# A change to a kernel

A Trainium2 kernel in raw Bass. Each change is traced through the code before it is run; then its result is given, and at the end why.

## The inputs

From the reference program:

~~~python
D_MODEL = 1024
BATCH = 1
SEQ = 2048
DEPTH = 1
GDN_HEADS = 4
GDN_DK = 128
GDN_DV = 128
CONV_K = 4
CHUNK = 64
ATTN_HEADS = 8
ATTN_DH = 64
DILATED_PAIRS = ((128, 1), (512, 4), (2048, 16))
QBLK = 128
NUM_BUCKETS = 32
REL_MAX_DIST = 2048
N_GROUPS = 4
EXPERTS_PER_GROUP = 8
N_EXPERTS = N_GROUPS * EXPERTS_PER_GROUP
TOP_K = 2
D_EXPERT = 256
MOE_BLK = 128
EPS = 1e-6
NEG_INF = -1e30
GDN_QK_W = GDN_HEADS * GDN_DK
GDN_V_W = GDN_HEADS * GDN_DV
ATTN_W = ATTN_HEADS * ATTN_DH
MIX_W = GDN_V_W + ATTN_W
GDN_CONV_W = 2 * GDN_QK_W + GDN_V_W
IN_COLS = GDN_CONV_W + GDN_V_W + 2 * GDN_HEADS + 3 * ATTN_W
kernel_name = "hybrid_gdn_dilated_attn_hmoe_block"
_drawn_inputs = setup_inputs
def setup_inputs(seed: int = 0) -> dict:
    key = jax.random.key(seed)
    ks = jax.random.split(key, 22)
    f32 = jnp.float32
    D = D_MODEL
    def nrm(k, shape, scale):
        return jax.random.normal(k, shape, f32) * scale
    dt = jnp.exp(jax.random.uniform(ks[8], (DEPTH, GDN_HEADS), f32, math.log(1e-3), math.log(1e-1)))
    return {
        "x": nrm(ks[0], (BATCH, SEQ, D), 1.0),
        "c": nrm(ks[1], (BATCH, D), 1.0),
        "w_ada": nrm(ks[2], (DEPTH, D, 6 * D), 0.5 * D ** -0.5),
        "b_ada": nrm(ks[3], (DEPTH, 6 * D), 0.02),
        "norm_mix": 1.0 + nrm(ks[4], (DEPTH, D), 0.02),
        "w_in": nrm(ks[5], (DEPTH, D, IN_COLS), D ** -0.5),
        "w_conv": nrm(ks[6], (DEPTH, CONV_K, GDN_CONV_W), CONV_K ** -0.5),
        "a_log": jnp.log(jax.random.uniform(ks[7], (DEPTH, GDN_HEADS), f32, 1.0, 16.0)),
        "dt_bias": dt + jnp.log(-jnp.expm1(-dt)),
        "gdn_norm": 1.0 + nrm(ks[9], (DEPTH, GDN_DV), 0.02),
        "attn_norm": 1.0 + nrm(ks[10], (DEPTH, ATTN_W), 0.02),
        "w_out": nrm(ks[11], (DEPTH, MIX_W, D), MIX_W ** -0.5),
        "rel_bias": nrm(ks[12], (NUM_BUCKETS, ATTN_HEADS), 0.5),
        "norm_ffn": 1.0 + nrm(ks[13], (DEPTH, D), 0.02),
        "w_router_group": nrm(ks[14], (DEPTH, D, N_GROUPS), D ** -0.5),
        "w_router_expert": nrm(ks[15], (DEPTH, D, N_EXPERTS), D ** -0.5),
        "w_gate": nrm(ks[16], (DEPTH, N_EXPERTS, D, D_EXPERT), D ** -0.5),
        "w_up": nrm(ks[17], (DEPTH, N_EXPERTS, D, D_EXPERT), D ** -0.5),
        "w_down": nrm(ks[18], (DEPTH, N_EXPERTS, D_EXPERT, D), D_EXPERT ** -0.5),
        "norm_final": 1.0 + nrm(ks[19], (D,), 0.02),
    }
def setup_inputs(seed=0):
    import zlib
    import numpy as np
    out = dict(_drawn_inputs(seed))
    spreads = {}
    factors = {'norm_mix': 3.374,
     'gdn_norm': 4.375,
     'attn_norm': 3.958,
     'norm_ffn': 2.683,
     'norm_final': 2.801}
    for name, (base, spread) in spreads.items():
        noise = np.random.default_rng([zlib.crc32(name.encode()), seed]).standard_normal(out[name].shape)
        drawn = base * np.exp(spread * noise) if base else spread * noise
        out[name] = __import__('jax').numpy.asarray(drawn.astype(out[name].dtype))
    for name, factor in factors.items():
        out[name] = (out[name] * factor).astype(out[name].dtype)
    return out
~~~

## The kernel

This version passes the check below. Parts that the changes do not touch are left out, as marked.

~~~python
import concourse.bass as bass
from concourse import mybir
from contextlib import ExitStack, contextmanager
F32 = mybir.dt.float32
I32 = mybir.dt.int32
U32 = mybir.dt.uint32
ALU = mybir.AluOpType
ACT = mybir.ActivationFunctionType
AX = mybir.AxisListType
P = 128
T = 2048
NT = T // P
D = 1024
# ... lines 14 to 17 left out
GH = 4
GW = GH * P
CONV = 4
NCONV = 3 * GH
AH = 8
DH = 64
AW = AH * DH
# ... lines 25 to 27 left out
NE = 32
NG = 4
EG = NE // NG
# ... lines 31 to 79 left out
class Chain:
    def __init__(self, eng, sem):
        self.eng, self.sem, self.base, self.n = eng, sem, 0, 0
    def __call__(self, ins):
        self.n += 1
        ins.then_inc(self.sem, 1)
        self.eng.wait_ge(self.sem, self.base + self.n)
    @contextmanager
    def loop(self, times, per):
        start, self.n = self.base + self.n, 0
        with self.eng.Fori(0, times) as i:
            self.base = i * per + start
            yield i
            assert self.n == per, (self.n, per)
        self.base, self.n = start + times * per, 0
class Signal:
    def __init__(self, sem, step, credit):
        self.inc, self.step, self.credit = (sem, step), step, credit
    def n(self, n):
        return self.inc[0], n * self.step + self.credit * self.step
class Room:
# ... lines 101 to 114 left out
    def sig(self, name, step=1, credit=1):
        s = Signal(self.plain(name), step, credit)
        self.all.append(s)
        return s
    def sigs(self, name, n=2, step=1, credit=1):
        return [self.sig(f"{name}{k}", step, credit) for k in range(n)]
# ... lines 121 to 130 left out
def adaln(nc, m, a):
    N = 6 * D // BANK // 2
    with Room(nc, "ada") as R:
# ... lines 134 to 140 left out
        eps = R.sb("eps", [P, 1])
        ssq = R.sb("ssq", [P, NT])
        std = R.sb("std", [P, NT])
        c_in, small_in = R.sig("c_in", 16), R.sig("small_in", 16)
        cb_ready, eps_set, std_ready = R.sig("cb_ready"), R.sig("eps_set"), R.sig("std_ready")
# ... lines 146 to 149 left out
        ps = m.ps
        with R.block() as block:
            @block.sync
            def _(sp):
# ... lines 154 to 157 left out
                with sp.Fori(0, N) as i:
# ... lines 159 to 164 left out
            def _(pe):
                pe.wait_ge(*cb_ready.n(1))
                with pe.Fori(0, N) as i:
# ... lines 168 to 174 left out
            def _(dve):
                link = Chain(dve, dve_self)
                nc.vector.memset(eps[:, :], EPS).then_inc(*eps_set.inc)
                dve.wait_ge(*c_in.n(1))
                nc.vector.tensor_copy(cb[:, :, :], ct[:, :].unsqueeze(2).to_broadcast([P, KD, P])).then_inc(*cb_ready.inc)
                with dve.Fori(0, N) as i:
# ... lines 181 to 189 left out
                dve.wait_ge(*std_ready.n(1))
                link(nc.vector.reciprocal(m.rstd[:, :], std[:, :]))
            @block.scalar
            def _(act):
                act.wait_ge(*eps_set.n(1))
                with act.Fori(0, NT // 2) as i:
# ... lines 196 to 198 left out
                    for b in range(2):
                        act.wait_ge(*x_in[b].n(i + 1))
                        nc.scalar.activation(junk[:, b, :], xb[:, b, :], ACT.Square, accum_out=ssq[:, bass.ds(2 * i + b, 1)]).then_inc(*x_used[b].inc)
                for b in range(2):
                    act.wait_ge(*x_used[b].n(NT // 2))
                nc.scalar.activation(std[:, :], ssq[:, :], ACT.Sqrt, bias=eps[:, :], scale=1.0 / D).then_inc(*std_ready.inc)
def project_tokens(nc, m, a):
    with Room(nc, "pt") as R:
# ... lines 207 to 212 left out
        w_in = R.sig("w_in", 16)
# ... lines 214 to 218 left out
        ps = m.ps
        gain, shift = m.mod[:, D:2 * D], m.mod[:, 0:D]
        with R.block() as block:
            @block.sync
            def _(sp):
                sp.dma_start(wt[:, :, :], a["w_tok"]).then_inc(*w_in.inc)
                with sp.Fori(0, NT // 2) as i:
# ... lines 226 to 229 left out
            def _(dve):
                def make_h(i, b):
                    dve.wait_ge(*x_in[b].n(i + 1))
                    dve.wait_ge(*tr_done[b].n(i))
                    nc.vector.scalar_tensor_tensor(h[:, b, :], xb[:, b, :], m.rstd[:, bass.ds(2 * i + b, 1)], gain, ALU.mult, ALU.mult).then_inc(*xg_ready[b].inc)
# ... lines 235 to 249 left out
                with dve.Fori(0, NT // 2 - 1) as i:
# ... lines 251 to 255 left out
            def _(pe):
# ... lines 257 to 259 left out
                with pe.Fori(0, NT // 2) as i:
# ... lines 261 to 274 left out
            def _(act):
                with act.Fori(0, NT // 2) as i:
# ... lines 277 to 292 left out
def project_channels(nc, m, a):
    HIST = CONV - 1
    with Room(nc, "pc") as R:
# ... lines 296 to 301 left out
        eps = R.sb("eps", [P, 1])
        small_in, zeroed = R.sig("small_in", 16), R.sig("zeroed")
# ... lines 304 to 306 left out
        ss_done, std_ready, ready, out = R.sigs("ss_done"), R.sigs("std_ready"), R.sigs("ready"), R.sigs("out", 2, 16)
        dve_self = R.plain("dve_self")
        ps = m.ps
        RUNS = ((0, GH, True, True), (GH, GH // 2, True, False), (NCONV // 2, AW // P, False, False))
        with R.block() as block:
            @block.sync
            def _(sp):
# ... lines 314 to 318 left out
                def store(i, conv):
                    for b in range(2):
                        if conv:
                            sp.wait_ge(*ready[b].n(i + 1))
                        else:
                            for g in range(4):
                                sp.wait_ge(*mm_read[g].n(2 * i + b + 1))
                        sp.dma_start(one(m.ch_d, 2 * i + b), cv[:, b, :]).then_inc(*out[b].inc)
                load(0)
                for first, n, conv, norm in RUNS:
                    with sp.Fori(first, first + n - (not conv)) as i:
                        load(i + 1)
                        store(i, conv)
                store(m.NCH // 2 - 1, False)
# ... lines 333 to 335 left out
            def _(pe):
                def norms(i, b):
                    pe.wait_ge(*sq_ready[b].n(i + 1))
                    pe.wait_ge(*std_ready[1 - b].n(i + b))
# ... lines 340 to 349 left out
                for first, n, conv, norm in RUNS:
                    if norm:
                        chunk(first, 0)
                        chunk(first, 1)
                        norms(first, 0)
                    with pe.Fori(first + norm, first + n) as i:
                        chunk(i, 0)
                        if norm:
                            norms(i - 1, 1)
                        chunk(i, 1)
                        if norm:
                            norms(i, 0)
                    if norm:
                        norms(first + n - 1, 1)
            @block.scalar
            def _(act):
                act.wait_ge(*zeroed.n(2))
                for first, n, conv, norm in RUNS:
                    with act.Fori(first, first + n) as i:
                        for b in range(2):
# ... lines 370 to 378 left out
                            if conv:
                                act.wait_ge(*cv_ready[b].n(i + 1))
                                nc.scalar.activation(cv[:, b, :], cv[:, b, :], ACT.Silu).then_inc(*(silu_ready if norm else ready)[b].inc)
                            if norm:
                                act.wait_ge(*silu_ready[b].n(i + 1))
                                act.wait_ge(*ss_done[1 - b].n(i + b))
                                nc.scalar.activation(sq[:, 0, :], cv[:, b, :], ACT.Square).then_inc(*sq_ready[b].inc)
                                act.wait_ge(*ss_done[b].n(i + 1))
                                act.wait_ge(*ready[1 - b].n(i + b))
                                nc.scalar.activation(rs[:, 0, :], ps[:, 4:8, :].rearrange("p g n -> p (g n)"), ACT.Sqrt, bias=eps[:, :]).then_inc(*std_ready[b].inc)
            @block.vector
            def _(dve):
                link = Chain(dve, dve_self)
                link(nc.vector.memset(eps[:, :], EPS))
# ... lines 393 to 395 left out
                for first, n, conv, norm in RUNS:
                    if not conv:
                        break
                    with link.loop(n, 2 * (3 + norm)) as j:
                        i = j + first
                        for b in range(2):
# ... lines 402 to 405 left out
                            for s in range(1, CONV):
                                ins = nc.vector.scalar_tensor_tensor(cv[:, b, :], pre[:, b, s:s + T], wc[:, bass.ds((2 * i + b) * CONV + s, 1)], cv[:, b, :], ALU.mult, ALU.add)
                                if s < CONV - 1:
                                    link(ins)
                            ins.then_inc(*cv_ready[b].inc)
                            if norm:
                                dve.wait_ge(*std_ready[b].n(i + 1))
                                link(nc.vector.reciprocal(rs[:, 0, :], rs[:, 0, :]))
                                nc.vector.tensor_tensor(cv[:, b, :], cv[:, b, :], rs[:, 0, :], ALU.mult).then_inc(*ready[b].inc)
def deltanet_gates(nc, m, a):
    N = NT * GH
    with Room(nc, "gg") as R:
# ... lines 418 to 421 left out
        small_in = R.sig("small_in", 16)
        y_ready, act_self, dve_self = R.sig("y_ready"), R.plain("act_self"), R.plain("dve_self")
        sp_ready, g_ready, sums_done, eg_ready, act_done = R.sig("sp_ready"), R.sig("g_ready"), R.sig("sums_done"), R.sig("eg_ready"), R.sig("act_done")
        diff_ready = R.sig("diff_ready")
        ps = m.ps
        ba = m.ba[:, :].rearrange("p (t n) -> p t n", n=8)
        last = ps[:, 1, 0:N]
        with R.block() as block:
# ... lines 430 to 434 left out
            def _(dve):
                link = Chain(dve, dve_self)
                dve.wait_ge(*small_in.n(2))
                nc.vector.tensor_tensor(y[:, :, :], ba[:, :, GH:8], dtb[:, :].unsqueeze(1).to_broadcast([P, NT, GH]), ALU.add).then_inc(*y_ready.inc)
                dve.wait_ge(*sp_ready.n(1))
                link(nc.vector.scalar_tensor_tensor(y[:, :, :], y[:, :, :], 0.0, t[:, 1, :, :], ALU.max, ALU.add))
                nc.vector.scalar_tensor_tensor(m.g[:, :, :], y[:, :, :], -1.0, al[:, :].unsqueeze(1).to_broadcast([P, NT, GH]), ALU.mult, ALU.mult).then_inc(*g_ready.inc)
# ... lines 442 to 447 left out
            def _(act):
# ... lines 449 to 453 left out
                link(nc.scalar.activation(t[:, 0, :, :], t[:, 0, :, :], ACT.Exp, scale=-1.0))
                nc.scalar.activation(t[:, 1, :, :], t[:, 0, :, :], ACT.Ln, bias=1.0).then_inc(*sp_ready.inc)
# ... lines 456 to 465 left out
def deltanet(nc, m, a):
    LEV = 7
    with Room(nc, "gd") as R:
# ... lines 469 to 476 left out
        r, u, o, o2 = pair("r"), pair("u"), pair("o"), pair("o2")
        st = R.sb("st", [P, 2, GH])
        state = R.sb("state", [P, GW])
        gain = R.sb("gain", [P, P])
        eps = R.sb("eps", [P, 1])
        ps = m.ps
        S = R.sigs
        gain_in = R.sig("gain_in", 16)
        state_set = R.sig("state_set")
        qkv_in, z_in = S("qkv_in", 2, 16), S("z_in", 2, 16)
        gu_ready, rows_done, dd_ready, dec_ready = S("gu_ready"), S("rows_done"), S("dd_ready"), S("dec_ready")
        erow_ready, qg_ready = S("erow_ready"), S("qg_ready")
        kk_done, kq_done, n_ready, aqk_ready = S("kk_done"), S("kq_done"), S("n_ready"), S("aqk_ready")
        kt_done, vt_done, kg_ready, vb_ready = S("kt_done"), S("vt_done"), S("kg_ready"), S("vb_ready")
        nt_done, nt_ready = S("nt_done"), S("nt_ready")
        d_ready, dt_ready = S("d_ready"), S("dt_ready")
# ... lines 493 to 499 stand in the diff
            return m.cst[:, col:col + P].unsqueeze(1).to_broadcast([P, GH, P])
        def h4(ap):
            return ap.rearrange("p (h n) -> p h n", h=GH)
        def hs(h):
            return slice(h * P, (h + 1) * P)
        with R.block() as block:
# ... lines 506 to 537 stand in the diff
                    for h in range(GH):
                        last = nc.tensor.matmul(ps[:, bank, hs(h)], lhs(h), rhs(h), start=True, stop=True)
                    last.then_inc(*done.inc)
                def q(b, h):
                    return qkv[:, b, h, :]
                def k(b, h):
                    return qkv[:, b, GH + h, :]
                pe.wait_ge(*state_set.n(1))
                with pe.Fori(0, NT // 2) as i:
                    for b in range(2):
                        B = 4 * b
                        pe.wait_ge(*gu_ready[b].n(i + 1))
                        pe.wait_ge(*o_ready[b].n(i))
                        nc.tensor.matmul(ps[:, B, :], m.ones, gu[:, b, :], start=True, stop=True).then_inc(*rows_done[b].inc)
# ... lines 552 to 555 left out
                        for h in range(GH):
                            last = nc.tensor.transpose(ps[:, B + 3, hs(h)], k(b, h), m.ident)
                        last.then_inc(*kt_done[b].inc)
                    for b in range(2):
                        B = 4 * b
                        pe.wait_ge(*n_ready[b].n(i + 1))
                        for h in range(GH):
                            last = nc.tensor.transpose(ps[:, B + 1, hs(h)], yy[:, b, hs(h)], m.ident)
                        last.then_inc(*nt_done[b].inc)
                        pe.wait_ge(*kg_ready[b].n(i + 1))
                        for h in range(GH):
                            last = nc.tensor.transpose(ps[:, B + 3, hs(h)], qkv[:, b, 2 * GH + h, :], m.ident)
                        last.then_inc(*vt_done[b].inc)
                    for l in range(1, LEV):
                        for b in range(2):
                            B = 4 * b
# ... lines 572 to 577 left out
                            heads(B, lambda h: nt[:, b, hs(h)], lambda h: dd[:, b, hs(h)], y_done[b])
                        for b in range(2):
                            B = 4 * b
                            pe.wait_ge(*y_ready[b].n((LEV - 1) * i + l))
                            pe.wait_ge(*dt_ready[b].n(LEV * i + l))
                            if l < LEV - 1:
                                heads(B + 1, lambda h: dt[:, b, hs(h)], lambda h: yy[:, b, hs(h)], zz_done[b])
                            heads(B + 2, lambda h: yy[:, b, hs(h)], lambda h: dt[:, b, hs(h)], zt_done[b])
                    for b in range(2):
                        B = 4 * b
                        pe.wait_ge(*s_ready[1 - b].n(i + b))
                        heads(B + 1, lambda h: k(b, h), lambda h: state[:, hs(h)], ks_done[b])
                        pe.wait_ge(*r_ready[b].n(i + 1))
                        pe.wait_ge(*dt_ready[b].n(LEV * i + LEV))
                        heads(B + 2, lambda h: dt[:, b, hs(h)], lambda h: r[:, b, hs(h)], u_done[b])
                        pe.wait_ge(*u_ready[b].n(i + 1))
                        pe.wait_ge(*qg_ready[b].n(i + 1))
                        heads(B + 3, lambda h: kg[:, b, hs(h)], lambda h: u[:, b, hs(h)], ds_done[b])
                        for h in range(GH):
                            nc.tensor.matmul(ps[:, B, hs(h)], qg[:, b, hs(h)], state[:, hs(h)], start=True, stop=False)
                            last = nc.tensor.matmul(ps[:, B, hs(h)], d2[:, b, hs(h)], u[:, b, hs(h)], start=False, stop=True)
                        last.then_inc(*o_done[b].inc)
            @block.scalar
            def _(act):
                with act.Fori(0, NT // 2) as i:
                    for b in range(2):
                        B = 4 * b
# ... lines 605 to 608 left out
                        nc.scalar.activation(d1[:, b, :], d1[:, b, :], ACT.Exp, scale=-1.0).then_inc(*dec_ready[b].inc)
# ... lines 610 to 612 left out
                        for h in range(GH):
                            ins = nc.scalar.activation(kg[:, b, hs(h)], ps[:, B + 3, hs(h)], ACT.Copy, scale=m.kdec[:, bass.ds((2 * i + b) * GH + h, 1)])
                        ins.then_inc(*kg_ready[b].inc)
                    for b in range(2):
                        B = 4 * b
                        act.wait_ge(*nt_done[b].n(i + 1))
                        nc.scalar.copy(nt[:, b, :], ps[:, B + 1, :]).then_inc(*nt_ready[b].inc)
                        act.wait_ge(*vt_done[b].n(i + 1))
                        for h in range(GH):
                            ins = nc.scalar.activation(vb[:, b, hs(h)], ps[:, B + 3, hs(h)], ACT.Copy, scale=m.beta[:, bass.ds((2 * i + b) * GH + h, 1)])
                        ins.then_inc(*vb_ready[b].inc)
                    for b in range(2):
                        B = 4 * b
                        act.wait_ge(*u_done[b].n(i + 1))
# ... lines 627 to 642 stand in the diff
                        B = 4 * b
                        dve.wait_ge(*rows_done[b].n(i + 1))
                        dve.wait_ge(*aqk_ready[b].n(i))
                        dve.wait_ge(*o_done[b].n(i))
                        for h in range(GH):
                            nc.vector.scalar_tensor_tensor(d1[:, b, hs(h)], ps[:, B, hs(h)], per_head(m.gsum, h), m.cst[:, C_PS:C_PS + P], ALU.subtract, ALU.add)
                            ins = nc.vector.scalar_tensor_tensor(d2[:, b, hs(h)], ps[:, B, hs(h)], per_head(m.gsum, h), m.cst[:, C_NI:C_NI + P], ALU.subtract, ALU.add)
                        ins.then_inc(*dd_ready[b].inc)
                    for b in range(2):
                        B = 4 * b
                        dve.wait_ge(*dec_ready[b].n(2 * i + 1))
                        dve.wait_ge(*kk_done[b].n(i + 1))
                        for h in range(GH):
                            ins = nc.vector.scalar_tensor_tensor(yy[:, b, hs(h)], ps[:, B + 1, hs(h)], per_head(m.beta, h), d1[:, b, hs(h)], ALU.mult, ALU.mult)
                        ins.then_inc(*n_ready[b].inc)
                        dve.wait_ge(*dec_ready[b].n(2 * i + 2))
                        dve.wait_ge(*kq_done[b].n(i + 1))
                        nc.vector.tensor_tensor(d2[:, b, :], d2[:, b, :], ps[:, B + 2, :], ALU.mult).then_inc(*aqk_ready[b].inc)
                    for b in range(2):
                        dve.wait_ge(*n_ready[b].n(i + 1))
                        link(nc.vector.tensor_tensor(h4(dd[:, b, :]), h4(yy[:, b, :]), c4(C_L), ALU.mult))
                        nc.vector.tensor_tensor(h4(dd[:, b, :]), ID4, h4(dd[:, b, :]), ALU.subtract).then_inc(*d_ready[b].inc)
                        dve.wait_ge(*nt_ready[b].n(i + 1))
                        link(nc.vector.tensor_tensor(h4(dt[:, b, :]), h4(nt[:, b, :]), c4(C_L1T), ALU.mult))
                        nc.vector.tensor_tensor(h4(dt[:, b, :]), ID4, h4(dt[:, b, :]), ALU.subtract).then_inc(*dt_ready[b].inc)
                    for l in range(1, LEV):
                        for b in range(2):
                            B = 4 * b
                            dve.wait_ge(*y_done[b].n((LEV - 1) * i + l))
                            nc.vector.tensor_tensor(h4(yy[:, b, :]), ps[:, B, :].rearrange("p (h n) -> p h n", h=GH), c4(C_L + l * P), ALU.mult).then_inc(*y_ready[b].inc)
                        for b in range(2):
                            B = 4 * b
                            if l < LEV - 1:
                                dve.wait_ge(*zz_done[b].n((LEV - 2) * i + l))
                                dve.wait_ge(*d_ready[b].n((LEV - 1) * i + l))
                                nc.vector.tensor_tensor(dd[:, b, :], dd[:, b, :], ps[:, B + 1, :], ALU.subtract).then_inc(*d_ready[b].inc)
                            dve.wait_ge(*zt_done[b].n((LEV - 1) * i + l))
                            dve.wait_ge(*dt_ready[b].n(LEV * i + l))
                            nc.vector.tensor_tensor(dt[:, b, :], dt[:, b, :], ps[:, B + 2, :], ALU.subtract).then_inc(*dt_ready[b].inc)
                    for b in range(2):
                        B = 4 * b
                        dve.wait_ge(*ks_done[b].n(i + 1))
                        dve.wait_ge(*vb_ready[b].n(i + 1))
                        for h in range(GH):
                            ins = nc.vector.scalar_tensor_tensor(r[:, b, hs(h)], ps[:, B + 1, hs(h)], per_head(m.nbe, h), vb[:, b, hs(h)], ALU.mult, ALU.add)
                        ins.then_inc(*r_ready[b].inc)
                        dve.wait_ge(*ds_done[b].n(i + 1))
                        dve.wait_ge(*o_done[b].n(i + 1))
# ... lines 691 to 705 stand in the diff
        rel = R.sb("rel", [NE, AH])
        hot = R.sb("hot", [NE, NB * BIAS_W])
        off = R.sb("off", [AH, NB * BIAS_W])
        rows = R.sb("rows", [AH, NB * BIAS_W])
        flip = R.sb("flip", [P, NB, AH, 2 * P])
        small_in, rows_out, flip_in = R.sig("small_in", 16), R.sig("rows_out", 16), R.sig("flip_in", 16)
        rows_done, rows_ready, done, read = R.sig("rows_done"), R.sig("rows_ready"), R.sig("done"), R.sig("read")
        ps = m.ps
        with R.block() as block:
            @block.sync
            def _(sp):
                sp.dma_start(rel[:, :], a["rel_bias"]).then_inc(*small_in.inc)
                sp.dma_start(hot[:, :], a["bucket_one"]).then_inc(*small_in.inc)
                sp.dma_start(off[:, :], a["bucket_off"]).then_inc(*small_in.inc)
                sp.wait_ge(*rows_ready.n(NB))
# ... lines 721 to 737 left out
            def _(dve):
# ... lines 739 to 742 left out
                for n in range(NB):
                    dve.wait_ge(*done.n(n + 1))
                    nc.vector.tensor_copy(m.bias[:, n, :, :].rearrange("p h k -> p (h k)"), ps[:, 4:8, :].rearrange("p b n -> p (b n)")).then_inc(*read.inc)
def attention(nc, m, a):
# ... lines 747 to 755 left out
    def units(eng):
        prev = None
        for run in RUNS:
# ... lines 759 to 762 left out
            if times > 1:
                with eng.Fori(0, times - 1) as i:
# ... lines 765 to 775 left out
    def place(unit):
        (_, branch, _, _, first), i, j = unit
        return branch, BR[branch][0], first(i, j)
    with Room(nc, "at") as R:
# ... lines 780 to 787 left out
        ps = m.ps
        qk_in = R.sig("qk_in", 16)
        v_in, out = R.sigs("v_in", 2, 16), R.sigs("out", 2, 16)
        q_ready, k_ready, o_ready = R.sigs("q_ready"), R.sigs("k_ready"), R.sigs("o_ready")
        s_done, s_read, max_ready, p_ready = R.sigs("s_done", credit=3), R.sigs("s_read"), R.sigs("max_ready"), R.sigs("p_ready")
        pt_done, pt_ready, pv_done = R.sigs("pt_done", credit=2), R.sigs("pt_ready"), R.sigs("pv_done", credit=3)
        with R.block() as block:
            @block.sync
            def _(sp):
                sp.dma_start(qk[:, :, :], m.ch_d[NCONV:m.NCH, :, :].rearrange("c p n -> p c n")).then_inc(*qk_in.inc)
                for unit, prev in units(sp):
                    if unit:
                        b, n, n2 = numbers(unit)
                        branch, dil, first = place(unit)
                        sp.wait_ge(*pv_done[1].n(n2 - 2))
                        if first_key(unit) == 0:
                            src = bass.AP(m.v_d.tensor, (first - P * dil) * AW, [[dil * AW, P], [P * dil * AW, 2], [1, AW]])
                            sp.dma_start(v[:, b, :, :], src).then_inc(*v_in[b].inc)
                        else:
                            src = bass.AP(m.v_d.tensor, first * AW, [[dil * AW, P], [1, AW]])
                            sp.dma_start(v[:, b, 1, :], src).then_inc(*v_in[b].inc)
                    if prev:
                        b, n, n2 = numbers(prev)
                        branch, dil, first = place(prev)
                        OW = AW + 2 * AH
                        sp.wait_ge(*o_ready[b].n(n + 1))
                        dst = bass.AP(m.o_d.tensor, branch * T * OW + first * OW, [[dil * OW, P], [1, OW]])
# ... lines 815 to 818 left out
            def _(pool):
                pool.wait_ge(*qk_in.n(1))
                for unit, prev in units(pool):
                    if unit:
                        b, n, n2 = numbers(unit)
                        lo = first_key(unit)
                        branch, dil, first = place(unit)
                        pool.wait_ge(*s_done[1].n(n2 - 2))
                        nc.gpsimd.tensor_copy(qb[:, b, :, :], qk[:, 0:STEPS, bass.DynSlice(first, P, step=dil)]).then_inc(*q_ready[b].inc)
                        nc.gpsimd.tensor_copy(kb[:, b, :, lo:], qk[:, STEPS:, bass.DynSlice(first - (P - lo) * dil, 2 * P - lo, step=dil)]).then_inc(*k_ready[b].inc)
            @block.tensor
            def _(pe):
# ... lines 831 to 850 left out
                def sums(unit, s):
                    b, n, n2 = numbers(unit)
                    e, c = s % 2, n2 + s // 2
                    if s == 0:
                        pe.wait_ge(*v_in[b].n(n + 1))
                        pe.wait_ge(*o_ready[b].n(n))
# ... lines 857 to 876 left out
            def _(dve):
                for unit, prev in units(dve):
                    if unit:
                        b, n, n2 = numbers(unit)
                        lo = first_key(unit)
                        for s in range(STEPS):
# ... lines 883 to 885 left out
                            nc.vector.scalar_tensor_tensor(p[:, s, :, lo:], ps[:, 2 * e:2 * e + 2, lo:2 * P], DH ** -0.5, m.bias[:, unit[0][1], 2 * s:2 * s + 2, lo:], ALU.mult, ALU.add).then_inc(*s_read[e].inc)
                            dve.wait_ge(*s_read[e].n(c + 1))
                            nc.vector.tensor_reduce(low[:, b, 2 * s:2 * s + 2], p[:, s, :, lo:], AX.X, ALU.max, negate=True).then_inc(*max_ready[e].inc)
                    if prev:
# ... lines 890 to 894 left out
                        nc.vector.tensor_copy(o[:, b, 0:AW], ps[:, 6 + b, :]).then_inc(*o_ready[b].inc)
            @block.scalar
            def _(act):
# ... lines 898 to 903 left out
                for unit, prev in units(act):
                    for s in range(STEPS):
# ... lines 906 to 909 left out
                        if unit:
# ... lines 911 to 913 left out
                            for h in range(2):
                                at = 2 * s + h
                                ins = nc.scalar.activation(p[:, s, h, lo:], p[:, s, h, lo:], ACT.Exp, bias=low[:, b, at:at + 1], accum_out=low[:, b, at + AH:at + AH + 1])
                            ins.then_inc(*p_ready[e].inc)
def steps(eng, last):
    pairs = (last - 1) // 2
    yield 0, 0, 0
    with eng.Fori(0, pairs) as i:
# ... lines 922 to 931 left out
def mix_out(nc, m, a):
    OW = AW + 2 * AH
    with Room(nc, "mo") as R:
        w = R.sb("w", [P, KD, D])
        wr = R.sb("wr", [P, KD, NG + NE])
        gain = R.sb("gain", [P, AW])
        eps = R.sb("eps", [P, 1])
# ... lines 939 to 951 left out
        ps = m.ps
        S = R.sigs
        w_in, eps_set = R.sig("w_in", 16), R.sig("eps_set")
        tile_in = S("tile_in", 2, 16)
        diff_ready, exp_ready, sum_ready, sq_ready, y_ready = S("diff_ready"), S("exp_ready"), S("sum_ready"), S("sq_ready"), S("y_ready")
        yt_done, yt_ready, w_done = S("yt_done"), S("yt_ready"), S("w_done")
        x2_ready, xsq_ready, h_ready = S("x2_ready"), S("xsq_ready"), S("h_ready")
        x2_out, h_out = S("x2_out", 2, 16), S("h_out", 2, 16)
        ht_done, ht_ready, lg_done, lg_ready = S("ht_done"), S("ht_ready"), S("lg_done"), S("lg_ready")
        dve_self, act_self = R.plain("dve_self"), R.plain("act_self")
        gate, gain2, shift2 = m.mod[:, 2 * D:3 * D], m.mod[:, 4 * D:5 * D], m.mod[:, 3 * D:4 * D]
        with R.block() as block:
            @block.sync
            def _(sp):
                sp.dma_start(gain[:, :], row_bc(a["attn_norm"], AW)).then_inc(*w_in.inc)
                sp.dma_start(w[:, :, :], a["w_out"]).then_inc(*w_in.inc)
                sp.dma_start(wr[:, :, :], a["w_router"]).then_inc(*w_in.inc)
                with sp.Fori(0, NT // 2) as i:
# ... lines 970 to 1011 left out
            def _(dve):
                link = Chain(dve, dve_self)
                nc.vector.memset(eps[:, :], EPS).then_inc(*eps_set.inc)
                dve.wait_ge(*w_in.n(3))
                def put_together(b, q):
# ... lines 1017 to 1020 left out
                    nc.vector.tensor_tensor(wt[:, b, :, :], lo[:, b, :].unsqueeze(1).to_broadcast([P, NB, AH]), low, ALU.subtract).then_inc(*diff_ready[b].inc)
                    dve.wait_ge(*exp_ready[b].n(q + 1))
                    link(nc.vector.tensor_tensor(ws[:, b, :, :], wt[:, b, :, :], o[:, b, :, AW + AH:OW], ALU.mult))
                    link(nc.vector.tensor_reduce(den[:, b, :], ws[:, b, :, :].rearrange("p n h -> p h n"), AX.X, ALU.add))
                    link(nc.vector.reciprocal(den[:, b, :], den[:, b, :]))
                    link(nc.vector.tensor_tensor(wt[:, b, :, :], wt[:, b, :, :], den[:, b, :].unsqueeze(1).to_broadcast([P, NB, AH]), ALU.mult))
                    for n in range(NB):
                        on = o[:, b, n, 0:AW].rearrange("p (h d) -> p h d", h=AH)
                        ins = nc.vector.tensor_tensor(on, on, wt[:, b, n, :].unsqueeze(2).to_broadcast([P, AH, DH]), ALU.mult)
                    link(ins)
# ... lines 1031 to 1033 left out
                    link(nc.vector.reciprocal(ss[:, b, 0:1], ss[:, b, 0:1]))
                    nc.vector.scalar_tensor_tensor(y[:, b, GW:2 * GW], o[:, b, 0, 0:AW], ss[:, b, 0:1], gain[:, :], ALU.mult, ALU.mult).then_inc(*y_ready[b].inc)
                def residual(b, q):
# ... lines 1037 to 1041 left out
                    link(nc.vector.reciprocal(ss[:, b, 1:2], ss[:, b, 1:2]))
# ... lines 1043 to 1050 left out
                with link.loop(NT // 2 - 1, 2 * (PT + RS)) as i:
# ... lines 1052 to 1057 left out
            def _(act):
# ... lines 1059 to 1061 left out
                def put_together(b, q):
# ... lines 1063 to 1065 left out
                    link(nc.scalar.activation(junk[:, 0:AW], o[:, b, 0, 0:AW], ACT.Square, accum_out=ss[:, b, 0:1]))
                    nc.scalar.activation(ss[:, b, 0:1], ss[:, b, 0:1], ACT.Sqrt, bias=eps[:, :], scale=1.0 / AW).then_inc(*sq_ready[b].inc)
# ... lines 1068 to 1076 left out
                def residual(t, b, q):
                    act.wait_ge(*x2_ready[b].n(q + 1))
                    link(nc.scalar.activation(junk[:, :], x2[:, b, :], ACT.Square, accum_out=ss[:, b, 1:2]))
                    nc.scalar.activation(ss[:, b, 1:2], ss[:, b, 1:2], ACT.Sqrt, bias=eps[:, :], scale=1.0 / D).then_inc(*xsq_ready[b].inc)
# ... lines 1081 to 1086 left out
                with link.loop(NT // 2 - 1, 4) as i:
# ... lines 1088 to 1100 left out
def route(nc, m, a):
    LW = NG + NE
    BIG = 64.0
    with Room(nc, "ro") as R:
# ... lines 1105 to 1126 left out
        first = R.sb("first", [P, NE + 1])
# ... lines 1128 to 1134 left out
        ps = m.ps
        dve_self = R.plain("dve_self")
        gsub_ready, gexp_ready, esub_ready, eexp_ready = R.sig("gsub_ready"), R.sig("gexp_ready"), R.sig("esub_ready"), R.sig("eexp_ready")
        both_ready, ranks_done, zero_set, zero_out, pos_ready = R.sig("both_ready"), R.sig("ranks_done"), R.sig("zero_set"), R.sig("zero_out", 16), R.sig("pos_ready")
        tok_out, tok_in = R.plain("tok_out"), R.sig("tok_in", 16)
        tok_all = R.sig("tok_all")
        lg = m.lg[:, :].rearrange("p (t n) -> p t n", n=LW)
        gl = lg[:, :, 0:NG]
        def over(ap, n):
            return ap.unsqueeze(2).to_broadcast([P, ap.shape[1], n])
        def iota(n):
            return m.cst[:, C_IOTA:C_IOTA + n].unsqueeze(1).to_broadcast([P, NT, n])
        with R.block() as block:
# ... lines 1148 to 1155 left out
            def _(dve):
                link = Chain(dve, dve_self)
                V = nc.vector
                def first_of(one_hot, values, top, n):
# ... lines 1160 to 1162 left out
                    link(V.tensor_reduce(idx[:, :], one_hot, AX.X, ALU.min))
# ... lines 1164 to 1166 left out
                link(V.tensor_reduce(gm[:, :], gl, AX.X, ALU.max))
# ... lines 1168 to 1170 left out
                link(V.tensor_reduce(gs[:, :], eg[:, :, :], AX.X, ALU.add))
                link(V.tensor_scalar(gone[:, :, :], gone[:, :, :], -NEG, NEG, ALU.mult, ALU.add))
                for g in range(NG):
                    ins = V.tensor_tensor(el[:, :, g * EG:(g + 1) * EG], lg[:, :, NG + g * EG:NG + (g + 1) * EG], gone[:, :, g:g + 1].to_broadcast([P, NT, EG]), ALU.add)
                link(ins)
                for n in range(2):
                    link(V.tensor_reduce(mx[:, n, :], el[:, :, :], AX.X, ALU.max))
# ... lines 1178 to 1184 left out
                link(V.reciprocal(m.gate[:, 0, :], gs[:, :]))
# ... lines 1186 to 1190 left out
                link(V.tensor_scalar(pad[:, :], carry[:, NT, :], float(P - 1), None, ALU.add))
# ... lines 1192 to 1197 left out
                link(V.tensor_tensor(el[:, :, :], el[:, :, :], pad[:, :].unsqueeze(1).to_broadcast([P, NT, NE]), ALU.add))
# ... lines 1199 to 1262 left out
def experts(nc, m, a):
    with Room(nc, "ex") as R:
# ... lines 1265 to 1274 left out
        ps = m.ps
        S = R.sigs
# ... lines 1277 to 1430 left out
def finish(nc, m, a):
    with Room(nc, "fi") as R:
# ... lines 1433 to 1435 left out
        gain = R.sb("gain", [P, D])
# ... lines 1437 to 1439 left out
        eps = R.sb("eps", [P, 1])
        S = R.sigs
        gain_in, eps_set = R.sig("gain_in", 16), R.sig("eps_set")
        x_in, yg_in, seen = S("x_in", 2, 16), [R.plain("yg_in0"), R.plain("yg_in1")], R.plain("seen")
        idx_ready, scaled, sum_ready, sq_ready, o_ready, out = S("idx_ready"), S("scaled"), S("sum_ready"), S("sq_ready"), S("o_ready"), S("out", 2, 16)
# ... lines 1445 to 1447 left out
        with R.block() as block:
            @block.sync
            def _(sp):
                sp.dma_start(gain[:, :], row_bc(a["norm_final"], D)).then_inc(*gain_in.inc)
# ... lines 1452 to 1468 left out
            def _(act):
                link = Chain(act, act_self)
                act.wait_ge(*eps_set.n(1))
                with link.loop(N, 2) as i:
                    for b in range(2):
                        act.wait_ge(yg_in[b], i * 32 + 32)
                        nc.scalar.activation(yg[:, b, 0, :], yg[:, b, 0, :], ACT.Copy, scale=m.gate[:, 0, bass.ds(2 * i + b, 1)]).then_inc(*scaled[b].inc)
                    for b in range(2):
                        act.wait_ge(*sum_ready[b].n(i + 1))
                        link(nc.scalar.activation(junk[:, :], o[:, b, :], ACT.Square, accum_out=ss[:, b:b + 1]))
                        nc.scalar.activation(ss[:, b:b + 1], ss[:, b:b + 1], ACT.Sqrt, bias=eps[:, :], scale=1.0 / D).then_inc(*sq_ready[b].inc)
                    for b in range(2):
                        act.wait_ge(*o_ready[b].n(i + 1))
# ... lines 1482 to 1485 left out
            def _(dve):
                link = Chain(dve, dve_self)
                V = nc.vector
                V.memset(eps[:, :], EPS).then_inc(*eps_set.inc)
# ... lines 1490 to 1492 left out
                def pair(i, ahead):
# ... lines 1494 to 1503 left out
                    for b in range(2):
                        dve.wait_ge(*sq_ready[b].n(i + 1))
                        link(V.reciprocal(ss[:, b:b + 1], ss[:, b:b + 1]))
                        V.scalar_tensor_tensor(o[:, b, :], o[:, b, :], ss[:, b:b + 1], gain[:, :], ALU.mult, ALU.mult).then_inc(*o_ready[b].inc)
# ... lines 1508 to 1515 left out
    with nc.sbuf_tensor("bias", [P, NB, AH, 2 * P], F32) as m.bias:
# ... lines 1517 to 1543 left out
        m.ps = ctx.enter_context(nc.psum_tensor("ps", [P, 8, BANK], F32))
# ... lines 1545 to 1598 left out
~~~

## The check

Each version is built for the chip and then run in the instruction-level simulator with its race detector on. The run must end, and the outputs must be finite and agree with the reference within bounds. A version can fail by a data race, a semaphore race, a deadlock, NaN or inf, wrong values, a read of memory that it has not written, or a refusal by the build. The simulator fills memory that was never written with NaN and refuses most reads of bytes that still belong to an earlier tile.

## Change 1, to the kernel above

~~~diff
--- before.py
+++ after.py
@@ -493,7 +493,7 @@
         y_done, y_ready, zz_done, zt_done = S("y_done"), S("y_ready"), S("zz_done"), S("zt_done")
         ks_done, r_ready, u_done, u_ready = S("ks_done"), S("r_ready"), S("u_done"), S("u_ready")
         o_done, ds_done, s_ready, o_ready = S("o_done"), S("ds_done"), S("s_ready"), S("o_ready")
-        osq_ready, std_ready, y_out_ready, out = S("osq_ready"), S("std_ready"), S("y_out_ready"), S("out", 2, 16)
+        osq_ready, std_ready, y_out_ready, out = S("osq_ready"), R.sig("std_ready"), S("y_out_ready"), S("out", 2, 16)
         dve_self, pool_self = R.plain("dve_self"), R.plain("pool_self")
         ID4 = m.ident.unsqueeze(1).to_broadcast([P, GH, P])
         def c4(col):
@@ -506,32 +506,59 @@
             @block.sync
             def _(sp):
                 sp.dma_start(gain[:, :], row_bc(a["gdn_norm"], P)).then_inc(*gain_in.inc)
-                with sp.Fori(0, NT // 2) as i:
+                def load_qkv(i):
                     for b in range(2):
                         sp.wait_ge(*qg_ready[b].n(i))
                         sp.wait_ge(*ks_done[b].n(i))
                         src = m.ch_d[0:NCONV, :, bass.ds((2 * i + b) * P, P)].rearrange("c p n -> p c n")
                         sp.dma_start(qkv[:, b, :, :], src).then_inc(*qkv_in[b].inc)
+                def load_z(i):
+                    for b in range(2):
                         sp.wait_ge(*y_out_ready[b].n(i))
                         sp.dma_start(z[:, b, :], one(m.z_d, 2 * i + b)).then_inc(*z_in[b].inc)
+                def store(i):
                     for b in range(2):
                         sp.wait_ge(*y_out_ready[b].n(i + 1))
                         sp.dma_start(one(m.y_d, 2 * i + b), o[:, b, :]).then_inc(*out[b].inc)
+                load_qkv(0)
+                load_z(0)
+                with sp.Fori(0, NT // 2 - 1) as i:
+                    load_qkv(i + 1)
+                    store(i)
+                    load_z(i + 1)
+                store(NT // 2 - 1)
                 for b in range(2):
                     sp.wait_ge(*out[b].n(NT // 2))
             @block.gpsimd
             def _(pool):
                 link = Chain(pool, pool_self)
                 pool.wait_ge(*gain_in.n(1))
-                with link.loop(NT // 2, 0) as i:
+                def decays(i):
                     for b in range(2):
                         pool.wait_ge(*rows_done[b].n(i))
                         nc.gpsimd.tensor_tensor(h4(gu[:, b, :]), c4(C_UI), m.g[:, bass.ds(2 * i + b, 1), :].rearrange("p a h -> p (a h)").unsqueeze(2).to_broadcast([P, GH, P]), ALU.mult).then_inc(*gu_ready[b].inc)
+                def decayed_q(i):
                     for b in range(2):
                         pool.wait_ge(*qkv_in[b].n(i + 1))
                         pool.wait_ge(*erow_ready[b].n(i + 1))
                         pool.wait_ge(*o_done[b].n(i))
                         nc.gpsimd.tensor_tensor(qg[:, b, :], qg[:, b, :], qkv[:, b, 0:GH, :].rearrange("p h n -> p (h n)"), ALU.mult).then_inc(*qg_ready[b].inc)
+                def norm(i):
+                    for b in range(2):
+                        pool.wait_ge(*o_ready[b].n(i + 1))
+                        link(nc.gpsimd.tensor_tensor(h4(o[:, b, :]), h4(o[:, b, :]), gain[:, :].unsqueeze(1).to_broadcast([P, GH, P]), ALU.mult))
+                        pool.wait_ge(*z_in[b].n(i + 1))
+                        link(nc.gpsimd.tensor_tensor(o[:, b, :], o[:, b, :], z[:, b, :], ALU.mult))
+                    pool.wait_ge(*std_ready.n(i + 1))
+                    for b in range(2):
+                        nc.gpsimd.tensor_tensor(h4(o[:, b, :]), h4(o[:, b, :]), st[:, b, :].unsqueeze(2).to_broadcast([P, GH, P]), ALU.divide).then_inc(*y_out_ready[b].inc)
+                decays(0)
+                with link.loop(NT // 2 - 1, 4) as i:
+                    decayed_q(i)
+                    decays(i + 1)
+                    norm(i)
+                decayed_q(NT // 2 - 1)
+                norm(NT // 2 - 1)
             @block.tensor
             def _(pe):
                 def heads(bank, lhs, rhs, done=None, **kw):
@@ -627,16 +654,20 @@
                         nc.scalar.copy(u[:, b, :], ps[:, B + 2, :]).then_inc(*u_ready[b].inc)
                         act.wait_ge(*o_done[b].n(i + 1))
                         act.wait_ge(*out[b].n(i))
+                        for h in range(GH):
+                            ins = nc.scalar.activation(o2[:, b, hs(h)], ps[:, B, hs(h)], ACT.Square, scale=float(P) ** -0.5, accum_out=st[:, b, h:h + 1])
+                        ins.then_inc(*osq_ready[b].inc)
                         nc.scalar.activation(o[:, b, :], ps[:, B, :], ACT.Copy, scale=float(P) ** -0.5).then_inc(*o_ready[b].inc)
+                    for b in range(2):
                         act.wait_ge(*osq_ready[b].n(i + 1))
-                        nc.scalar.activation(st[:, b, :], st[:, b, :], ACT.Sqrt, bias=eps[:, :], scale=1.0 / P).then_inc(*std_ready[b].inc)
+                    nc.scalar.activation(st[:, :, :], st[:, :, :], ACT.Sqrt, bias=eps[:, :], scale=1.0 / P).then_inc(*std_ready.inc)
             @block.vector
             def _(dve):
                 link = Chain(dve, dve_self)
                 link(nc.vector.memset(eps[:, :], EPS))
                 nc.vector.memset(state[:, :], 0.0).then_inc(*state_set.inc)
                 dve.wait_ge(*gain_in.n(1))
-                with link.loop(NT // 2, 2 * 6) as i:
+                with link.loop(NT // 2, 2 * 2) as i:
                     def per_head(tab, h):
                         return tab[:, bass.ds(b * GH + 2 * GH * i + h, 1)]
                     for b in range(2):
@@ -691,15 +722,6 @@
                         for h in range(GH):
                             ins = nc.vector.scalar_tensor_tensor(state[:, hs(h)], state[:, hs(h)], per_head(m.sdec, h), ps[:, B + 3, hs(h)], ALU.mult, ALU.add)
                         ins.then_inc(*s_ready[b].inc)
-                        dve.wait_ge(*o_ready[b].n(i + 1))
-                        link(nc.vector.tensor_tensor(o2[:, b, :], o[:, b, :], o[:, b, :], ALU.mult))
-                        nc.vector.tensor_reduce(st[:, b, :], h4(o2[:, b, :]), AX.X, ALU.add).then_inc(*osq_ready[b].inc)
-                        link(nc.vector.tensor_tensor(h4(o[:, b, :]), h4(o[:, b, :]), gain[:, :].unsqueeze(1).to_broadcast([P, GH, P]), ALU.mult))
-                        dve.wait_ge(*z_in[b].n(i + 1))
-                        link(nc.vector.tensor_tensor(o[:, b, :], o[:, b, :], z[:, b, :], ALU.mult))
-                        dve.wait_ge(*std_ready[b].n(i + 1))
-                        link(nc.vector.reciprocal(st[:, b, :], st[:, b, :]))
-                        nc.vector.tensor_tensor(h4(o[:, b, :]), h4(o[:, b, :]), st[:, b, :].unsqueeze(2).to_broadcast([P, GH, P]), ALU.mult).then_inc(*y_out_ready[b].inc)
                         dve.wait_ge(*s_ready[b].n(i + 1))
 def bias_tables(nc, m, a):
     with Room(nc, "bt") as R:
~~~

### Trace

1. The diff in order.
 - `std_ready` becomes one signal instead of a pair.
 - SP: the loop is split into `load_qkv`, `load_z` and `store`, and the qkv load runs one trip ahead.
 - Pool: `decays`, `decayed_q` and `norm`. `norm` takes over the gain, z and scaling work on `o`, with `ALU.divide` by `st`. The link loop is 7 trips of 4.
 - ACT: four `Square` activations from bank B into `o2` with `accum_out` in `st`, and one `Sqrt` over both halves of `st`.
 - DVE: link count 12 becomes 4, and the output norm block is removed.

2. Chain counts. DVE has two `link` calls per b left (the `dd` and `dt` masks), so 4 per trip, matching `2 * 2`. The removed block held four per b, and 6 - 4 = 2. Pool's `norm` links twice per b, 4 per trip. Trip 0 waits 1..4 and trip 6 waits 25..28. After the loop base is 28, so `norm(7)` waits 29..32. Both asserts hold.

3. Arithmetic. Before, `o = ps * P**-0.5`, squares summed, Sqrt with scale 1/P and eps, reciprocal, multiply. Now `Square` receives the scale inside, so it forms the same (ps * P**-0.5)^2. `accum_out` fills one column per head, as in `adaln`, where no zeroing appears on the printed lines. The Sqrt is the same and the divide equals reciprocal and multiply. Gain and z commute with the per-head scale. The values agree up to rounding.

4. Does ACT overwrite `st` while Pool still divides by it? In trip i, Square b follows `act.wait_ge(*out[b].n(i))`. For i = 1 that needs store 0 of b to have landed, which waited `y_out_ready[b].n(1)`, the increment on that b's divide. So `st[:, b, :]` is free. The Sqrt over both halves comes after both such waits and both `osq_ready` waits. In trip 0 there is no earlier reader. Closed.

5. `o`: ACT writes after `out[b].n(i)`; Pool waits `o_ready[b].n(i + 1)`, links gain, waits `z_in`, links z, waits `std_ready`, then divides. All steps stay on the same partitions, so the Q7 cores do not cross, and the links order them anyway. SP stores after `y_out_ready`. `o2` is now touched by ACT alone. Closed.

6. `eps` lost its route through DVE's `osq_ready`. The memset is linked, then DVE increments `state_set`, PE waits for it, and ACT waits for `o_done`. The Sqrt is still ordered after the memset.

7. Bank B: Squares and Copy both read it after `o_done`. PE waits `o_ready[b].n(i)` before the next `rows` matmul. `o_ready` sits on the Copy, issued after the Squares, and the Trainium skill's PSUM page gives ScalarE a strict FIFO queue. Of this half's banks, DVE meanwhile reads B+3 only. No collision there.

8. SP run by hand. Prologue: qkv 0, z 0. Trip 0: `load_qkv(1)` needs `qg_ready` and `ks_done` for trip 0, then `store(0)`, `load_z(1)`. Trip 6 loads 7, and `store(7)` follows. Readers of qkv are Pool (through `qg_ready`) and PE, whose last use is `k(b, h)` in the ks matmul. `z` reloads after `y_out_ready[b].n(i + 1)`. Each of `qkv_in`, `z_in` and `out` has one DMA in flight per b, issued after the earlier waiters passed. No mixed increments.

9. `gu`: `decays(i + 1)` waits `rows_done[b].n(i + 1)`, so the matmul of trip i has read `gu`. The last call has index 7 and `m.g` rows 14 and 15. In bounds.

10. Can the queues lock? `load_qkv(i + 1)` needs `ks_done[1]` of trip i, which needs `s_ready[0]`, so PE's o and ds for b = 0, so `u_ready[0]` from ACT. ACT for b = 1 has first to pass `out[0].n(i)`, served by `store(i - 1)` one SP trip earlier. That store needs `norm(i - 1)`, which follows `decays(i)`, needing only the trip i-1 rows matmul. `decayed_q(i)` needs the `erow` of trip i, whose `gu` came from `decays(i)`. `norm(i)` needs z i, loaded in trip i-1. No cycle.

11. The early qkv load removes an implicit order. Formerly `load_qkv(i + 1)` stood behind `y_out_ready`, incremented by DVE after the state update. Now PE may begin trip i+1 earlier. Bank B+1 was last read for `r`, and PE waited `r_ready`; bank B+2 for `u`, and PE waited `u_ready`. Bank B+3 was last read by the state update. For b = 0 PE waited `s_ready[0].n(i + 1)` in the b = 1 part. For b = 1, bank 7, is the kt transpose ordered after DVE's read? The printed wait on `s_ready[1]` comes later, before the ks matmul. The lines between `rows_done` and this transpose (552 to 555) are left out. They include the kk and kq products and their waits, so whether `s_ready[b]` is among them cannot be settled. Printed lines neither show nor exclude a fault.

12. Other buffers after the removed DVE waits: `d2` is rewritten after `o_done[b].n(i)`; `r` after `ks_done`; `state` after `o_done` and `ds_done`. ACT's later write of `qg` follows `o_done`, behind PE's `qg_ready` wait. `nt` is rewritten after `nt_done` and `dt` after `nt_ready`. None used the removed waits.

13. Operands: Pool's `divide` has all operands in SBUF, with shapes [P, 4, 128] and the broadcast of `st` along the last dim. The Trainium skill does not say whether Pool takes divide. ACT reads PSUM and writes SBUF, which is allowed. No PSUM operand reaches Pool.

14. Forecast: the riskiest new access is the earlier kt transpose into bank 7 against DVE's state update, resting on omitted waits. The riskiest fully printed one is ACT's rewrite of `st`, closed by `act.wait_ge(*out[b].n(i))`. Counts, values and waits on the printed lines agree, so a pass is expected, with residual risk in bank 7 and the Pool divide.

Verdict before the run: it passes the check (chance of passing: 80 in 100).

### Result

The version was refused by the build.

~~~text
AssertionError: tensor_tensor on nc.gpsimd: divide with in0 dt.float32, in1 dt.float32 and out dt.float32 has no Pool-engine datapath: with a floating-point out the Pool engine runs only pow, or add, subtract and mult on floating-point inputs (neuron-cc: NCC_IBIR766 "the Pool engine only supports pow/add/subtract/mult for float TensorTensor", or NCC_IXCG966 / NCC_IXCG083 when in0 is a 32- or 64-bit integer); use nc.vector.tensor_tensor
  line 1583, in block_kernel: phase(nc, m, a)
  line 532, in deltanet: @block.gpsimd
  line 559, in _: norm(i)
  line 554, in norm: nc.gpsimd.tensor_tensor(h4(o[:, b, :]), h4(o[:, b, :]), st[:, b, :].unsqueeze(2).to_broadcast([P, GH, P]), ALU.divide).then_inc(*y_out_ready[b].inc)
~~~

## Trying a fix

The build rejects `tensor_tensor` on `nc.gpsimd`: with a floating-point output, Pool has no divide datapath. Its trace names line 554, the final operation in `norm(i)`. The change moved scaling from DVE to Pool and replaced DVE's `reciprocal` and multiply with `ALU.divide`; `o` and `st` are both float32. Steps 13 and 14 left this operation as a risk. The other printed Pool compute calls in the changed block use `ALU.mult`, so no sibling needs mending. Pool must receive the reciprocal of the finished standard deviations and multiply by it. One DVE reciprocal over both halves, after `std_ready`, supplies it; a new `rstd_ready` orders Pool's reads after that write. This keeps the norm on Pool and avoids ScalarE's `Reciprocal`, which has known accuracy issues according to the Trainium skill's ScalarE page.

~~~diff
--- before.py
+++ after.py
@@ -495,4 +495,5 @@
         o_done, ds_done, s_ready, o_ready = S("o_done"), S("ds_done"), S("s_ready"), S("o_ready")
         osq_ready, std_ready, y_out_ready, out = S("osq_ready"), R.sig("std_ready"), S("y_out_ready"), S("out", 2, 16)
+        rstd_ready = R.sig("rstd_ready")
         dve_self, pool_self = R.plain("dve_self"), R.plain("pool_self")
         ID4 = m.ident.unsqueeze(1).to_broadcast([P, GH, P])
@@ -550,7 +551,7 @@
                         pool.wait_ge(*z_in[b].n(i + 1))
                         link(nc.gpsimd.tensor_tensor(o[:, b, :], o[:, b, :], z[:, b, :], ALU.mult))
-                    pool.wait_ge(*std_ready.n(i + 1))
-                    for b in range(2):
-                        nc.gpsimd.tensor_tensor(h4(o[:, b, :]), h4(o[:, b, :]), st[:, b, :].unsqueeze(2).to_broadcast([P, GH, P]), ALU.divide).then_inc(*y_out_ready[b].inc)
+                    pool.wait_ge(*rstd_ready.n(i + 1))
+                    for b in range(2):
+                        nc.gpsimd.tensor_tensor(h4(o[:, b, :]), h4(o[:, b, :]), st[:, b, :].unsqueeze(2).to_broadcast([P, GH, P]), ALU.mult).then_inc(*y_out_ready[b].inc)
                 decays(0)
                 with link.loop(NT // 2 - 1, 4) as i:
@@ -724,4 +725,6 @@
                         ins.then_inc(*s_ready[b].inc)
                         dve.wait_ge(*s_ready[b].n(i + 1))
+                    dve.wait_ge(*std_ready.n(i + 1))
+                    nc.vector.reciprocal(st[:, :, :], st[:, :, :]).then_inc(*rstd_ready.inc)
 def bias_tables(nc, m, a):
     with Room(nc, "bt") as R:
~~~

Pool now runs only multiplies. DVE waits once per trip for ACT, after both state updates, and Pool waits for its reciprocal, so `st` is ordered from Square through scaling. `norm(i - 1)` needs only the reciprocal of trip i-1, so no wait cycle appears. The link count stays 4, and the semaphore count returns to that before the change. The main residual risk is the earlier transpose into bank 7, which rests on omitted waits. Chance of passing: 84 in 100.

The patched version passed the check.

The run confirms that a multiply by DVE's reciprocal passes on Pool; the patched version was not run on a chip. The patch cures the fault and keeps the norm's multiplies on Pool; the reciprocal is back on DVE. It gives up overlap: DVE cannot start trip i+1 before ACT's Sqrt of trip i. "`norm(i - 1)` needs only the reciprocal" is false: it also waits for `o_ready` and `z_in`. "DVE waits once per trip for ACT" counts just the new wait; `dec_ready` and `nt_ready` are others.

## Why change 1 failed

The rule that decides the case comes from the message: with a floating-point out, a `tensor_tensor` on Pool runs only pow, or add, subtract and mult on floating-point inputs. It applies while the program is being built, whatever the semaphores would do. Before the change, DVE did this scaling with a reciprocal and a multiply, so Pool was never asked for the operation.

The trace in hindsight. Step 13 went wrong. It reached the deciding operator, checked shapes and memory, and left open whether Pool takes it. Step 14 then ranked it only as residual risk, though a new operator is certain to be judged by the build. The printed code gave a hint, though not the rule: the other float Pool `tensor_tensor` calls printed use `ALU.mult`, and the removed lines obtained the same result by a DVE `reciprocal` and a multiply.

Step 14 also ranked the kt transpose into bank 7 first. The patched version keeps the early qkv load and the same PE code, and it passed, so the simulator met no fault there; the omitted PE lines stay unseen. The counts of step 2, 7 trips of 4 and a last wait of 32, recount correctly.

To carry over. When a change moves elementwise float work to the Pool engine, check each ALU operator as well as memory and shapes: a float32 `tensor_tensor` there may add, subtract, mult or pow, and a divide is refused by the build.
